# A change to a kernel

A Trainium2 kernel in raw Bass. Each change is traced through the code before it is run; then its result is given, and at the end why.

## The inputs

From the reference program:

~~~python
D_MODEL = 1024
BATCH = 1
SEQ = 256
DEPTH = 1
DEC_BATCH = 1
DEC_SEQ = 1024
PAST_LEN = 128
HEAD_DIM = 64
MIX_WIDTH = D_MODEL
ATTN_WIDTH = MIX_WIDTH // 2
GMLP_WIDTH = MIX_WIDTH - ATTN_WIDTH
N_ATTN_HEADS = ATTN_WIDTH // HEAD_DIM
N_GMLP_GROUPS = GMLP_WIDTH // HEAD_DIM
IN_PROJ_WIDTH = 3 * ATTN_WIDTH + 2 * GMLP_WIDTH
GMLP_CHUNK = 128
DILATED_BRANCHES = ((128, 1), (512, 4), (2048, 16))
ATTN_BLOCK = 64
N_REL_BUCKETS = 32
REL_MAX_DISTANCE = 1024
N_EXPERTS = 16
EC_CAPACITY_FACTOR = 2
D_FF_EXPERT = 2816
DEEPNORM_ALPHA = (2 * DEPTH) ** 0.25
DEEPNORM_BETA = (8 * DEPTH) ** -0.25
LN_EPS = 1e-5
kernel_name = 'hybrid_dilated_attn_gmlp_ec_moe_encoder'
_drawn_inputs = setup_inputs
def setup_inputs(seed: int = 0) -> dict:
    key = jax.random.key(seed)
    ks = jax.random.split(key, 20)
    f32 = jnp.float32
    nrm = lambda k, shape, s: jax.random.normal(k, shape, f32) * s
    return {
        'x_prompt': nrm(ks[0], (BATCH, SEQ, D_MODEL), 1.0),
        'x_sample': nrm(ks[1], (DEC_BATCH, DEC_SEQ, D_MODEL), 1.0),
        'rel_bias_table': nrm(ks[2], (N_REL_BUCKETS, N_ATTN_HEADS), 0.5),
        'w_in': nrm(ks[3], (DEPTH, D_MODEL, IN_PROJ_WIDTH), D_MODEL ** -0.5),
        'b_in': nrm(ks[4], (DEPTH, IN_PROJ_WIDTH), 0.02),
        'gmlp_ln_g': 1.0 + nrm(ks[5], (DEPTH, GMLP_WIDTH), 0.02),
        'gmlp_ln_b': nrm(ks[6], (DEPTH, GMLP_WIDTH), 0.02),
        'gmlp_w_s': nrm(ks[7], (DEPTH, N_GMLP_GROUPS, GMLP_CHUNK, GMLP_CHUNK), GMLP_CHUNK ** -0.5),
        'gmlp_b_s': 1.0 + nrm(ks[8], (DEPTH, N_GMLP_GROUPS, GMLP_CHUNK), 0.02),
        'w_out': nrm(ks[9], (DEPTH, MIX_WIDTH, D_MODEL), MIX_WIDTH ** -0.5 * DEEPNORM_BETA),
        'ln1_g': 1.0 + nrm(ks[10], (DEPTH, D_MODEL), 0.02),
        'ln1_b': nrm(ks[11], (DEPTH, D_MODEL), 0.02),
        'w_router': nrm(ks[12], (DEPTH, D_MODEL, N_EXPERTS), D_MODEL ** -0.5),
        'w_gate': nrm(ks[13], (DEPTH, N_EXPERTS, D_MODEL, D_FF_EXPERT), D_MODEL ** -0.5),
        'w_up': nrm(ks[14], (DEPTH, N_EXPERTS, D_MODEL, D_FF_EXPERT), D_MODEL ** -0.5),
        'w_down': nrm(ks[15], (DEPTH, N_EXPERTS, D_FF_EXPERT, D_MODEL), D_FF_EXPERT ** -0.5 * DEEPNORM_BETA),
        'ln2_g': 1.0 + nrm(ks[16], (DEPTH, D_MODEL), 0.02),
        'ln2_b': nrm(ks[17], (DEPTH, D_MODEL), 0.02),
    }
def setup_inputs(seed=0):
    import zlib
    import numpy as np
    out = dict(_drawn_inputs(seed))
    spreads = {}
    factors = {'b_in': 4.726,
     'gmlp_ln_g': 28.297,
     'gmlp_ln_b': 29.089,
     'gmlp_b_s': 32.613,
     'ln1_b': 2.676,
     'ln2_g': 8.137,
     'ln2_b': 8.21,
     'rel_bias_table': 5.874,
     'ln1_g': 2.688}
    for name, (base, spread) in spreads.items():
        noise = np.random.default_rng([zlib.crc32(name.encode()), seed]).standard_normal(out[name].shape)
        drawn = base * np.exp(spread * noise) if base else spread * noise
        out[name] = __import__('jax').numpy.asarray(drawn.astype(out[name].dtype))
    for name, factor in factors.items():
        out[name] = (out[name] * factor).astype(out[name].dtype)
    return out
~~~

## The kernel

This version passes the check below. Parts that the changes do not touch are left out, as marked.

~~~python
import math
from contextlib import ExitStack
import numpy as np
import concourse.bass as bass
from concourse import mybir
F32 = mybir.dt.float32
F32R = mybir.dt.float32r
U32 = mybir.dt.uint32
ALU = mybir.AluOpType
ACT = mybir.ActivationFunctionType
AX_X = mybir.AxisListType.X
P = 128
D = 1024
KT = D // P
L_PROMPT, L_SAMPLE = 256, 1024
TOKENS = L_PROMPT + L_SAMPLE
TILES = TOKENS // P
PT = L_PROMPT // P
HEADS, HD = 8, 64
AW = HEADS * HD
E_IN = 5 * AW
EXPERTS, FF = 16, 2816
FT = FF // P
CAP_P, CAP_S = 2 * L_PROMPT // EXPERTS, 2 * L_SAMPLE // EXPERTS
SLOTS = CAP_S + CAP_P
ALPHA = 2.0 ** 0.25
EPS = 1e-5
N_BUCKETS, MAX_DIST = 32, 1024
REL = 2 * L_SAMPLE
BIAS_W = L_SAMPLE - P + L_SAMPLE
MASKED = -1e30
CHUNK = 512
CHUNKS = [(c, min(CHUNK, FF - c)) for c in range(0, FF, CHUNK)]
NC = len(CHUNKS)
GU_UNITS = 44
UNITS = GU_UNITS + FT
RING = 20
SPLIT = 6
W_COLS = 256
UW = 1024
QUARTER = 256
FIN_RING = 4
def chunk_of(u):
    c = min(u // 8, NC - 1)
    nk = UW // CHUNKS[c][1]
    pair = (u - 8 * c) // 2
    return c, range(nk * pair, nk * pair + nk), u % 2
BATCH_ENDS = [11, 23, 35, 43, 55, 65]
NB = len(BATCH_ENDS)
FIRST_OF_BATCH = {end - (end - ([-1] + BATCH_ENDS)[i]) + 1: i for i, end in enumerate(BATCH_ENDS)}
CHUNK_END = [8 * c + 7 for c in range(NC - 1)] + [GU_UNITS - 1]
SHORT_BATCH = [min(i for i, b in enumerate(BATCH_ENDS) if b >= end) for end in CHUNK_END]
TURN_AT = [19, 27, 31, 39, 47, 51]
XS_TURN_AT = 55
LAST_SHORT_AT = 60
FIRST_UNITS = 5
FIN_AT = [16, 20, 25, 29, 34, 38, 43, 47, 52, 56]
def relative_rows():
    rel = (L_SAMPLE - 1) - np.arange(REL)
    half = N_BUCKETS // 2
    n = np.abs(rel)
    max_exact = half // 2
    large = max_exact + (np.log(np.maximum(n, 1) / max_exact) / np.log(MAX_DIST / max_exact)
                         * (half - max_exact)).astype(np.int32)
    bucket = np.where(rel > 0, half, 0) + np.where(n < max_exact, n, np.minimum(large, half - 1))
    count = sum(((n <= w // 2) & (n % d == 0)).astype(np.int64) for w, d in ((128, 1), (512, 4), (2048, 16)))
    rows = np.zeros((N_BUCKETS + 1, REL), np.float32)
    rows[bucket, np.arange(REL)] = 1.0
    rows[N_BUCKETS] = np.where(count > 0, np.log(np.maximum(count, 1)), MASKED)
    return rows
def build(nc, a, outs):
# ... lines 72 to 74 left out
    x1_d = nc.dram_tensor("x1_rows", (TOKENS, D), F32, kind="Internal").ap()
    acc_d = nc.dram_tensor("acc_rows", (TOKENS, D), F32, kind="Internal").ap()
    rel_d = nc.dram_tensor("rel_bias", (HEADS, REL), F32, kind="Internal").ap()
    def token_rows(prompt, sample, t):
        return prompt[0, t * P:(t + 1) * P, :] if t < PT else sample[0, (t - PT) * P:(t - PT + 1) * P, :]
    with ExitStack() as ctx:
        def sem(name):
            return ctx.enter_context(nc.semaphore(name))
        psum = ctx.enter_context(nc.psum_tensor("banks", [P, 8, 512], F32))
        HI, LO = 0, 1
        def place(name, start, *shape, dt=F32):
            with ExitStack() as alone:
                if start:
                    alone.enter_context(nc.sbuf_tensor(name + "_below", [P, start], F32))
                return alone.enter_context(nc.sbuf_tensor(name, [P, *shape], dt))[(slice(None),) * (1 + len(shape))]
# ... lines 90 to 109 left out
        def q_tile(et):
            return qT_first[:, et, :] if et < 3 else qT_last[:, 0, :]
# ... lines 112 to 136 left out
        top_val, top_idx, top_idf = top[:, 0, :], top[:, 1, :].bitcast(U32), top[:, 2, :]
# ... lines 138 to 140 left out
        idx = place("idx", 52896, 3, EXPERTS)[:, :, :].bitcast(U32)
# ... lines 142 to 158 left out
        ln2_g, ln2_b = ln2[:, 0, :], ln2[:, 1, :]
        rows_p = place("last_rows_short", 50112, QUARTER)
        fin = [place(f"fin{i}", at, D) for i, at in enumerate((43712, 46784, 51392, 45760))]
# ... lines 162 to 165 left out
        id4 = place("quarter_rows", 17408, P)
# ... lines 167 to 169 left out
        ident = place("ident", 52480, P)
# ... lines 171 to 209 left out
        s_top, s_topT, s_idx_long, s_idx = sem("top_ready"), sem("topT_done"), sem("idx_long_ready"), sem("idx_ready")
# ... lines 211 to 214 left out
        s_hT, s_hh, s_hp, s_hid = sem("hT_done"), sem("hT_high"), sem("hT_short"), sem("hT_low")
        s_gath, s_gath_p = sem("gathered"), sem("gathered_short")
        s_xsT, s_xsTp, s_xsH, s_xsL, s_xsP = sem("xsT_done"), sem("xsT_short_done"), sem("xs_high"), sem("xs_low"), sem("xs_short")
        s_ys, s_scat = sem("ys_ready"), sem("scattered")
        s_acc = [sem(f"acc_in{i}") for i in range(FIN_RING)]
        s_fst, s_frs, s_norm, s_fin = sem("fin_stats_done"), sem("fin_rstd"), sem("normalised"), sem("fin_ready")
        s_ln2, s_out = sem("ln2_in"), [sem(f"out_stored{i}") for i in range(FIN_RING)]
        s_rows15, s_res15, s_lfin = sem("last_rows_in"), sem("last_rows_out"), sem("last_ready")
        AHEAD = 2
        jobs = []
        for t in range(TILES + AHEAD):
            if t < TILES:
                jobs += [("xT", (t, i), "dve") for i in range(2)]
# ... lines 228 to 231 left out
        CH = [(0, 512), (512, 512), (1024, 256)]
        BLOCKS = [("gv", 4 * AW), ("gu", 3 * AW), ("v", 2 * AW), ("k", AW), ("q", 0)]
        WUNITS = [(name, half, c + half * W_COLS) for name, c in BLOCKS for half in range(AW // W_COLS)]
# ... lines 235 to 253 left out
        NU = len(units)
        glen = (L_PROMPT, L_SAMPLE)
        HU = NU // HEADS
        PIECES = [(0, L_PROMPT), (L_PROMPT, L_SAMPLE)]
        HIGH_STEPS = [(what, piece) for piece in range(2) for what in ("k again", "q", "k")]
        LOW_STEPS = [(what, piece) for piece in range(2) for what in ("q", "k")]
        gtile = (0, PT)
        def tile_at(i):
            return (i + PT) % TILES
        def pair(e, c):
            first = (7 * e + c) % 3 * 2
            return first, first + 1
        def short_bank(e, c):
            return 6 + (7 * e + c) % 2
        def xs_banks(e):
            return *pair(e - 1, NC - 2), pair(e - 1, NC - 1)[1], short_bank(e - 1, NC - 1)
        block = ctx.enter_context(nc.Block())
        def unit_src(e, u):
            if u < GU_UNITS:
                c, ks, kind = chunk_of(u)
                c0, n = CHUNKS[c]
                return (w_gate, w_up)[kind][e, ks[0] * P:(ks[-1] + 1) * P, c0:c0 + n].rearrange("(k p) f -> p k f", p=P)
            return w_down[e, (u - GU_UNITS) * P:(u - GU_UNITS + 1) * P, :]
        def unit_dst(n):
            if n % UNITS < GU_UNITS:
                return raw[:, n % RING, :].rearrange("p (k f) -> p k f", k=len(chunk_of(n % UNITS)[1]))
            return raw[:, n % RING, :]
        @block.sync
        def _(sp):
            def load_win(n):
                if n >= 2:
                    sp.wait_ge(s_wl, n - 1)
                c = WUNITS[n][2]
                sp.dma_start(win_raw[:, n % 2], w_in[:, c:c + W_COLS].rearrange("(k p) f -> p k f", p=P)).then_inc(s_win[n % 2], 16)
# ... lines 288 to 313 left out
            def load_relT(h):
                if h >= 2:
                    sp.wait_ge(s_scored, 10 * (h - 1))
                src = bass.AP(tensor=rel_d.tensor, offset=h * REL, ap=[[1, P], [1, BIAS_W]])
                sp.dma_start(relT[:, h % 2, :], src).then_inc(s_relT[h % 2], 16)
# ... lines 319 to 324 left out
            def load_x(t):
                if t >= 2:
                    sp.wait_ge(s_res, t - 1)
                sp.dma_start(x_again[:, t % 2], token_rows(a["x_prompt"], a["x_sample"], tile_at(t))).then_inc(s_xa[t % 2], 16)
# ... lines 329 to 344 left out
                sp.wait_ge(s_x1st[i], 32 * (TILES // 2))
            for u in range(RING):
                if u == 12:
                    sp.wait_ge(s_x1T, TILES)
                if u == 14:
                    sp.wait_ge(s_log, TILES)
                if u == 16:
                    sp.wait_ge(s_idx, 1)
                sp.dma_start(unit_dst(u), unit_src(0, u)).then_inc(s_unit_in[u], 16)
            for i, name in enumerate(("ln2_g", "ln2_b")):
                sp.dma_start(ln2[:, i, :], a[name][0:1, :].to_broadcast([P, D])).then_inc(s_ln2, 16)
            for n in range(RING, EXPERTS * UNITS):
                e, u = divmod(n - RING, UNITS)
# ... lines 358 to 361 left out
        def _(pe):
# ... lines 363 to 365 left out
            def job(name):
                n = jn[0]
                assert jobs[n][0] == name
                if n >= 8:
                    eng, c = jobs[n - 8][2], freed[n - 8]
                    if c > waited[eng]:
                        pe.wait_ge(s_free[eng], c)
                        waited[eng] = c
                jn[0] += 1
                return psum[:, n % 8, :], jobs[n][1]
            def three_parts(out, w_of, x_of, first, last_one):
                for n, (wp, xp) in enumerate(((HI, HI), (HI, LO), (LO, HI))):
                    last = nc.tensor.matmul(out, w_of(wp), x_of(xp), start=first and n == 0, stop=last_one and n == 2)
                return last
            def turn_x(t):
                pe.wait_ge(s_x[t], 16)
                for i in range(2):
                    bank, _ = job("xT")
                    for k in range(4):
                        last = nc.tensor.transpose(bank[:, k * P:(k + 1) * P], x_rows[:, t, (4 * i + k) * P:(4 * i + k + 1) * P], ident)
                    last.then_inc(s_job, 1)
            def rows_unit(name, w, t):
                bank, _ = job(name)
                for k in range(KT):
                    last = three_parts(bank[:, 0:W_COLS], lambda p: x_parts[:, p, k, t * P:(t + 1) * P],
                                       lambda p: w[:, p, k, :], k == 0, k == KT - 1)
                last.then_inc(s_job, 1)
# ... lines 393 to 498 left out
            def x1_transposes(t):
                pe.wait_ge(s_x1, t + 1)
                for k in range(KT):
                    last = nc.tensor.transpose(psum[:, 6 + k // 4, k % 4 * P:(k % 4 + 1) * P], x1[:, t % 2, k * P:(k + 1) * P], ident)
                last.then_inc(s_x1T, 1)
            def logit_parts(t):
                pe.wait_ge(s_x1Tc, t + 1)
                if t >= 1:
                    pe.wait_ge(s_affTc, t)
                for j in range(2):
                    for g in range(4):
                        last = nc.tensor.matmul(psum[32 * g:32 * g + 32, 1, 0:P], wr[:, 2 * g + j, :], x1T[:, t % 2, 2 * g + j, :],
                                                start=j == 0, stop=j == 1)
                last.then_inc(s_lp, 1)
            def logits(t):
                pe.wait_ge(s_lpc, t + 1)
                nc.tensor.matmul(psum[:, 1, 0:EXPERTS], lpart, addup, start=True, stop=True).then_inc(s_log, 1)
            def aff_transpose(t):
                pe.wait_ge(s_aff, t + 1)
                if t >= 1:
                    pe.wait_ge(s_affTc, t)
                nc.tensor.transpose(psum[:, 1, 0:P], aff[:, t % 2, :], ident).then_inc(s_affT, 1)
            for t in range(TILES + 1):
                if t < TILES:
# ... lines 523 to 530 left out
                    x1_transposes(t - 1)
                if t >= 1:
                    logit_parts(t - 1)
            logits(TILES - 1)
            aff_transpose(TILES - 1)
            pe.wait_ge(s_top, 1)
            nc.tensor.transpose(psum[:, 0, 0:80], top_val[0:80, :], ident[0:80, 0:80])
            nc.tensor.transpose(psum[:, 1, 0:80], top_idf[0:80, :], ident[0:80, 0:80])
            nc.tensor.transpose(psum[:, 2, 0:80], id4[0:80, :], ident[0:80, 0:80]).then_inc(s_topT, 1)
            def xs_transposes(e):
                banks = xs_banks(e)
                pe.wait_ge(s_gath, 16 * (e + 1))
                for k in range(KT):
                    last = nc.tensor.transpose(psum[:, banks[k // 4], k % 4 * P:(k % 4 + 1) * P], xs[:, k * P:(k + 1) * P], ident)
                last.then_inc(s_xsT, 1)
                if e % 4 == 0:
                    pe.wait_ge(s_gath_p, 16 * (e // 4 + 1))
                    for k in range(KT):
                        last = nc.tensor.transpose(psum[:, banks[2 + k // 4], k % 4 * P:(k % 4 + 1) * P], xs_p[:, k * P:(k + 1) * P], ident)
                    last.then_inc(s_xsTp, 1)
            pe.wait_ge(s_idx, 1)
            xs_transposes(0)
            def gate_up(e, u):
                c, ks, kind = chunk_of(u)
                n, slot, C = CHUNKS[c][1], (e * UNITS + u) % SPLIT, e * NC + c
                if c == NC - 1 and kind == 0:
                    return
                if ks[0] == 0 and (kind == 0 or c == NC - 1):
                    if c == 2 and e:
                        pe.wait_ge(s_ys, e)
                    elif c != 2 and C >= 3:
                        pe.wait_ge(s_hid, C - 2 if c > 2 else C - 1)
                        pe.wait_ge(s_hp, C - 2 if c > 2 else C - 1)
                both = c == NC - 1
                out = psum[:, pair(e, c)[0], :].rearrange("p (j f) -> p j f", j=2) if both else psum[:, pair(e, c)[kind], 0:n]
                for i, k in enumerate(ks):
                    w_hi, w_lo = (w_parts[:, part, slot - 1:slot + 1, i * n:(i + 1) * n] if both else w_parts[:, part, slot, i * n:(i + 1) * n]
                                  for part in (HI, LO))
                    nc.tensor.matmul(out, xs_parts[:, HI, k, :], w_hi, start=k == 0, stop=False)
                    nc.tensor.matmul(out, xs_parts[:, LO, k, :], w_hi, start=False, stop=False)
                    last = nc.tensor.matmul(out, xs_parts[:, HI, k, :], w_lo, start=False, stop=k == KT - 1)
                last.then_inc(s_unit, 2 if both else 1)
            def short_gate_up(e, end):
                first = BATCH_ENDS[BATCH_ENDS.index(end) - 1] + 1 if end != BATCH_ENDS[0] else 0
                if first == 0:
                    pe.wait_ge(s_xsP, e // 4 + 1)
                for u in range(first, end + 1, 2):
# ... lines 578 to 581 left out
                    elif ks[0] == 0 and c != 1 and e * NC + c >= 2:
                        pe.wait_ge(s_mul_p, e * NC + c - 1 if c else e * NC)
                    for i, k in enumerate(ks):
                        for g in range(4):
# ... lines 586 to 590 left out
            def hidden_transposes(e, c):
                C, n = e * NC + c, CHUNKS[c][1]
                gate_bank, up_bank = pair(e, c)
                pe.wait_ge(s_mul, C + 1)
                pe.wait_ge(s_mul_p, C + 1)
                for i in range(n // P):
                    nc.tensor.transpose(psum[:, gate_bank, i * P:(i + 1) * P], hid[:, c % 2, i * P:(i + 1) * P], ident)
                nc.tensor.transpose(psum[0:n // 4, up_bank, 0:P], hid_p[:, c % 2, 0:n // 4], ident).then_inc(s_hT, 1)
            def down(e, f):
                slot = (e * UNITS + GU_UNITS + f) % SPLIT
# ... lines 601 to 611 left out
            def short_down(e, end):
                first = BATCH_ENDS[BATCH_ENDS.index(end) - 1] + 1 - GU_UNITS
                if first == 0:
                    pe.wait_ge(s_mul_p, e * NC + NC - 1)
                pe.wait_ge(s_hp, e * NC + (end - GU_UNITS) // 4 + 1)
                for f in range(first, end - GU_UNITS + 1):
                    for g in range(4):
                        last = nc.tensor.matmul(psum[32 * g:32 * g + 32, short_bank(e, NC), 0:QUARTER], h_short[:, f, :],
                                                raw[:, (e * UNITS + GU_UNITS + f) % RING, g * QUARTER:(g + 1) * QUARTER],
                                                start=f == 0, stop=f == FT - 1)
                last.then_inc(s_raw, 1)
            for e in range(EXPERTS):
                pe.wait_ge(s_xsL, 2 * (e + 1))
                for u in range(UNITS):
                    pe.wait_ge(s_lo, e * UNITS + u + 1)
                    if u < GU_UNITS:
                        gate_up(e, u)
                    else:
                        down(e, u - GU_UNITS)
                    if u in TURN_AT:
                        hidden_transposes(e, TURN_AT.index(u))
                    if u == XS_TURN_AT and e < EXPERTS - 1:
                        pe.wait_ge(s_hid, e * NC + NC - 1)
                        pe.wait_ge(s_hp, e * NC + (NC if (e + 1) % 4 == 0 else NC - 1))
                        pe.wait_ge(s_mul_p, e * NC + NC)
                        xs_transposes(e + 1)
# ... lines 638 to 644 left out
        def _(act):
            act.dma_start(rowb, a["b_in"][0:1, 4 * AW:5 * AW].to_broadcast([P, AW])).then_inc(s_rowb, 16)
            act.dma_start(table[0:N_BUCKETS, :], a["rel_bias_table"]).then_inc(s_rel_in, 16)
            def split_win(u):
                act.wait_ge(s_win[u % 2], 16 * (u // 2 + 1))
                if u >= 2:
                    act.wait_ge(s_job, unit_jobs[u - 2])
                nc.scalar.copy(win_parts[:, HI, u % 2], win_raw[:, u % 2]).then_inc(s_wh, 1)
# ... lines 653 to 697 left out
            def split_high(step):
                h, (what, piece) = step // len(HIGH_STEPS), HIGH_STEPS[step % len(HIGH_STEPS)]
                c0, cn = PIECES[piece]
                here, cols = slice(HD * (h % 2), HD * (h % 2) + HD), slice(c0, c0 + cn)
                there = slice(HD - HD * (h % 2), 2 * HD - HD * (h % 2))
                if h >= 2 and step % len(HIGH_STEPS) == 0:
                    act.wait_ge(s_qk, HU * (h - 1))
                src = (q_tile(h // 2) if what == "q" else kT[:, h // 2, :])[here, cols]
                dst = (q_parts if what == "q" else k_high)[there if what == "k again" else here, h % 2, cols]
                nc.scalar.copy(dst, src).then_inc(s_sh, 1)
# ... lines 708 to 711 left out
            for n in range(NU + 3):
# ... lines 713 to 723 left out
                if n < NU:
                    L = glen[units[n][1]]
# ... lines 726 to 730 left out
            def cat_copy(t):
                if t >= 2:
                    act.wait_ge(s_mix, t - 1)
                tokens = slice(tile_at(t) * P, (tile_at(t) + 1) * P)
                nc.scalar.copy(catT[:, HI, t % 2, 0:4], attT[:, :, tokens])
                nc.scalar.copy(catT[:, HI, t % 2, 4:8], gmT[:, :, tokens]).then_inc(s_ch, 1)
# ... lines 737 to 760 left out
                    nc.scalar.mul(ax1[:, m % 2], x1[:, m % 2], ALPHA).then_inc(s_ax1, 1)
                    act.wait_ge(s_x1T, m + 1)
                    if m >= 2:
                        act.wait_ge(s_lp, m - 1)
                    nc.scalar.copy(x1T[:, m % 2], psum[:, 6:8, :].rearrange("p b (k c) -> p (b k) c", c=P)).then_inc(s_x1Tc, 1)
            def xs_copy(e):
                act.wait_ge(s_xsT, e + 1)
                banks = xs_banks(e)
                for b in range(2):
                    nc.scalar.copy(xs_parts[:, HI, 4 * b:4 * b + 4, :], psum[:, banks[b], :].rearrange("p (k c) -> p k c", k=4)).then_inc(s_xsH, 1)
                if e % 4 == 0:
                    act.wait_ge(s_xsTp, e // 4 + 1)
                    for b in range(2):
                        last = nc.scalar.copy(xs_short[:, 4 * b:4 * b + 4, :], psum[:, banks[2 + b], :].rearrange("p (k c) -> p k c", k=4))
                    last.then_inc(s_xsP, 1)
            def silu(e, c):
                n = CHUNKS[c][1]
                act.wait_ge(s_unit, e * UNITS + CHUNK_END[c] + 1)
                if e * NC + c >= 2:
                    act.wait_ge(s_mul, e * NC + c - 1)
                nc.scalar.activation(sg[:, c % 2, 0:n], psum[:, pair(e, c)[0], 0:n], ACT.Silu).then_inc(s_silu, 1)
            def silu_short(e, c):
                n4 = CHUNKS[c][1] // 4
                act.wait_ge(s_raw, e * NB + SHORT_BATCH[c] + 1)
                if e * NC + c >= 2:
                    act.wait_ge(s_mul_p, e * NC + c - 1)
                nc.scalar.activation(sg_p[:, c % 2, 0:n4], psum[:, short_bank(e, c), 0:n4], ACT.Silu).then_inc(s_silu_p, 1)
            def hidden_high(e, c):
                f0, nf = CHUNKS[c][0] // P, CHUNKS[c][1] // P
                gate_bank, up_bank = pair(e, c)
                act.wait_ge(s_hT, e * NC + c + 1)
                nc.scalar.copy(h_parts[:, HI, f0:f0 + nf, :], psum[:, gate_bank, 0:nf * P].rearrange("p (f s) -> p f s", s=P)).then_inc(s_hh, 1)
                if nf == 4:
                    nc.scalar.copy(h_short[:, f0:f0 + 4, :],
                                   psum[:, up_bank, 0:P].rearrange("p (f s) -> p f s", s=CAP_P)).then_inc(s_hp, 1)
                else:
                    quarters = psum[0:64, up_bank, 0:P].rearrange("p (f i s) -> p f i s", i=2, s=CAP_P)
                    nc.scalar.copy(h_short[0:64, f0:f0 + 2, :], quarters[:, :, 0, :])
                    nc.scalar.copy(h_short[64:P, f0:f0 + 2, :], quarters[:, :, 1, :]).then_inc(s_hp, 1)
            def ys_rows(e):
                act.wait_ge(s_unit, e * UNITS + UNITS)
                if e:
                    act.wait_ge(s_scat, e * 32)
                for half in range(2):
                    nc.scalar.activation(ys[:, 512 * half:512 * half + 512], psum[:, pair(e, NC)[half], :], ACT.Copy, scale=gates[:, 0, e:e + 1])
            def ys_short(e):
                act.wait_ge(s_raw, e * NB + NB)
                nc.scalar.activation(ys_p, psum[:, short_bank(e, NC), 0:QUARTER], ACT.Copy, scale=gates[:, 1, e:e + 1]).then_inc(s_ys, 1)
            def normalise(i):
                act.wait_ge(s_frs, i + 1)
                nc.scalar.activation(fin[i % FIN_RING], fin[i % FIN_RING], ACT.Identity,
                                     bias=nmr[:, i:i + 1], scale=rstd[:, i:i + 1]).then_inc(s_norm, 1)
            def store(i):
                act.wait_ge(s_fin, i + 1)
                act.dma_start(token_rows(out_prompt, out_sample, i), fin[i % FIN_RING]).then_inc(s_out[i % FIN_RING], 16)
            def unit_high(n):
                act.wait_ge(s_unit_in[n % RING], 16 * (n // RING + 1))
                if n >= SPLIT:
                    act.wait_ge(s_unit, n - SPLIT + 1)
                nc.scalar.copy(w_parts[:, HI, n % SPLIT, :], raw[:, n % RING, :]).then_inc(s_hi, 1)
# ... lines 821 to 847 left out
        def _(dve):
            chain = [0]
            def link(ins):
                chain[0] += 1
                ins.then_inc(s_dch, 1)
                dve.wait_ge(s_dch, chain[0])
            nc.vector.memset(table[N_BUCKETS:N_BUCKETS + 1, :], 1.0).then_inc(s_table1, 1)
            def gmlp_stats(t):
                dve.wait_ge(s_gelu, TILES + t + 1)
                if t:
                    dve.wait_ge(s_stat, t)
                link(nc.vector.bn_stats(stats[:, 0, :], vn[:, t, :]))
                nc.vector.bn_aggr(mv[:, t, :], stats[:, 0, :]).then_inc(s_stat, 1)
            def gmlp_norm(t):
                dve.wait_ge(s_rstd, t + 1)
                link(nc.vector.scalar_tensor_tensor(vn[:, t, :], vn[:, t, :], mv[:, t, 0:1], gln_g, ALU.subtract, ALU.mult))
                nc.vector.scalar_tensor_tensor(vn[:, t, :], vn[:, t, :], rstd[:, t:t + 1], gln_b, ALU.mult, ALU.add).then_inc(s_vn, 1)
            def low(out, whole, high):
                return nc.vector.tensor_tensor(out, whole, high.bitcast(F32), ALU.subtract)
            def split_win(u):
                dve.wait_ge(s_wh, u + 1)
                low(win_parts[:, LO, u % 2], win_raw[:, u % 2], win_parts[:, HI, u % 2]).then_inc(s_wl, 1)
# ... lines 870 to 922 left out
            def split_low(step):
                h, (what, piece) = step // len(LOW_STEPS), LOW_STEPS[step % len(LOW_STEPS)]
                c0, cn = PIECES[piece]
                here, cols = slice(HD * (h % 2), HD * (h % 2) + HD), slice(c0, c0 + cn)
                there = slice(HD - HD * (h % 2), 2 * HD - HD * (h % 2))
                dve.wait_ge(s_sh, len(HIGH_STEPS) * h + HIGH_STEPS.index((what, piece)) + 1)
                if what == "q":
                    low(q_parts[there, h % 2, cols], q_tile(h // 2)[here, cols], q_parts[here, h % 2, cols]).then_inc(s_sl, 1)
                else:
                    low(k_low[here, h % 2, cols], kT[here, h // 2, cols], k_high[here, h % 2, cols]).then_inc(s_sl, 1)
# ... lines 933 to 938 left out
            for n in range(NU + 7):
# ... lines 940 to 942 left out
                if n < NU:
                    h, g, qt = units[n]
                    L = glen[g]
# ... lines 946 to 971 left out
            def cat_low(t):
                dve.wait_ge(s_ch, t + 1)
                tokens = slice(tile_at(t) * P, (tile_at(t) + 1) * P)
                low(catT[:, LO, t % 2, 0:4], attT[:, :, tokens], catT[:, HI, t % 2, 0:4])
                low(catT[:, LO, t % 2, 4:8], gmT[:, :, tokens], catT[:, HI, t % 2, 4:8]).then_inc(s_catTc, 1)
# ... lines 977 to 1000 left out
            def link_res(ins, t):
                ins.then_inc(s_res, 1)
                dve.wait_ge(s_res, t + 1)
            def soft_max(t):
                dve.wait_ge(s_log, t + 1)
                if t:
                    dve.wait_ge(s_smx, t)
                link(nc.vector.reduce_max(lmx, psum[:, 1, 0:EXPERTS], AX_X))
                nc.vector.tensor_scalar(smx[:, t % 2:t % 2 + 1], lmx, -1.0, None, ALU.mult).then_inc(s_smx, 1)
            def soft_norm(t):
                dve.wait_ge(s_sexp, t + 1)
                if t >= 2:
                    dve.wait_ge(s_affT, t - 1)
                dve.wait_ge(s_aff, t) if t else dve.wait_ge(s_att, NU)
                link(nc.vector.reciprocal(rden[:, 0:1], ssum[:, t % 2:t % 2 + 1]))
                nc.vector.tensor_scalar(aff[:, t % 2, 0:EXPERTS], aff_e[:, t % 2], rden[:, 0:1], None, ALU.mult).then_inc(s_aff, 1)
            def aff_copy(t):
                dve.wait_ge(s_affT, t + 1)
                half, col = divmod(t, 4)
                dst = aff_a[32 * half:32 * half + EXPERTS, col * P:(col + 1) * P]
                nc.vector.tensor_copy(dst, psum[0:EXPERTS, 1, 0:P]).then_inc(s_affTc, 1)
            dve.wait_ge(s_ln1, 48)
            link(nc.vector.tensor_tensor(addup, ident[:, 0:EXPERTS], ident[:, 32:32 + EXPERTS], ALU.add))
            link(nc.vector.tensor_tensor(addup, addup, ident[:, 64:64 + EXPERTS], ALU.add))
            nc.vector.tensor_tensor(addup, addup, ident[:, 96:96 + EXPERTS], ALU.add).then_inc(s_addup, 1)
            cat_low(0)
            for k in range(KT):
# ... lines 1028 to 1030 left out
                low(wout_lo[:, k, :], wout[:, k, :], wout_hi[:, k, :]).then_inc(s_ol, 1)
            dve.wait_ge(s_ol, KT)
            link(nc.vector.memset(aff, 0.0))
            link(nc.vector.memset(top[0:80], 0.0))
            link(nc.vector.memset(aff_a[0:80, :], -1.0))
            lists = (aff_a, aff_b)
            def top_round(i, rows):
                cur, nxt = lists[i % 2], lists[(i + 1) % 2]
                v8 = top_val[0:rows, 8 * i:8 * i + 8]
                link(nc.vector.max(v8, cur[0:rows, :]))
                nc.vector.max_index(top_idx[0:rows, 8 * i:8 * i + 8], v8, cur[0:rows, :])
                link(nc.vector.match_replace(nxt[0:rows, :], v8, cur[0:rows, :], -1.0))
            LONG = TILES - PT
# ... lines 1044 to 1060 left out
            aff_copy(TILES - 1)
            for i in range(9, 12):
                top_round(i, 48)
            dve.wait_ge(s_affTc, TILES)
            for i in range(12, CAP_S // 8):
                top_round(i, 80)
            link(nc.vector.memset(id4[0:80, :], 0.0))
            link(nc.vector.tensor_copy(top_idf[0:80, :], top_idx[0:80, :]))
            mine = slice(CAP_S - CAP_P, CAP_S)
            for g in range(4):
                if g < 3:
                    nc.vector.tensor_copy(top_val[64:80, 32 * g:32 * g + 32], top_val[64:80, mine])
                nc.vector.tensor_scalar(id4[64:80, 32 * g:32 * g + 32], top_idf[64:80, mine], 4.0, float(g), ALU.mult, ALU.add)
            nc.vector.tensor_copy(top_idf[64:80, 0:CAP_P], top_idf[64:80, mine])
            v1, i1, v2, i2 = top_val[0:EXPERTS, :], top_idf[0:EXPERTS, :], second[0:EXPERTS, 0, :], second[0:EXPERTS, 1, :]
            won = first_wins[0:EXPERTS, :]
            nc.vector.tensor_scalar(i2, top_idf[32:48, ::-1], float(L_PROMPT + L_SAMPLE // 2), None, ALU.add)
            nc.vector.tensor_scalar(i1, i1, float(L_PROMPT), None, ALU.add)
            link(nc.vector.tensor_copy(v2, top_val[32:48, ::-1]))
            nc.vector.tensor_tensor(won, v1, v2, ALU.is_ge)
            link(nc.vector.tensor_tensor(i1, i1, i2, ALU.subtract))
            nc.vector.tensor_tensor(v1, v1, v2, ALU.max)
            link(nc.vector.tensor_tensor(i1, i1, won, ALU.mult))
            nc.vector.tensor_tensor(i1, i1, i2, ALU.add).then_inc(s_top, 1)
            dve.wait_ge(s_topT, 1)
            nc.vector.tensor_copy(idx[:, 0, :], psum[:, 1, 0:EXPERTS]).then_inc(s_idx_long, 1)
            nc.vector.tensor_copy(idx[:, 1, :], psum[:, 1, 64:64 + EXPERTS])
            for g in range(2):
                nc.vector.tensor_copy(gates[:, g, :], psum[:, 0, 64 * g:64 * g + EXPERTS])
            nc.vector.tensor_copy(idx[:, 2, :], psum[:, 2, 64:80])
            for g in range(4):
                nc.vector.tensor_scalar(idx_four[32 * g:32 * g + 32, :], psum[32 * g:32 * g + 32, 2, 64 + g:80:4], -float(g), 0.25,
                                        ALU.add, ALU.mult)
            nc.vector.tensor_scalar(out_idx[:, 0:1], psum[:, 1, EXPERTS - 1:EXPERTS], -float(L_PROMPT), None, ALU.add).then_inc(s_idx, 1)
            def xs_low(e):
                for b in range(2):
                    ks = slice(4 * b, 4 * b + 4)
                    dve.wait_ge(s_xsH, 2 * e + b + 1)
                    low(xs_parts[:, LO, ks, :], psum[:, xs_banks(e)[b], :].rearrange("p (k c) -> p k c", k=4), xs_parts[:, HI, ks, :]).then_inc(s_xsL, 1)
            def hidden(e, c):
                n = CHUNKS[c][1]
                dve.wait_ge(s_silu, e * NC + c + 1)
                dve.wait_ge(s_unit, e * UNITS + CHUNK_END[c] + 1)
                if e * NC + c >= 2:
                    dve.wait_ge(s_hT, e * NC + c - 1)
                up = psum[:, pair(e, c)[0], n:2 * n] if c == NC - 1 else psum[:, pair(e, c)[1], 0:n]
                nc.vector.tensor_tensor(hid[:, c % 2, 0:n], sg[:, c % 2, 0:n], up, ALU.mult).then_inc(s_mul, 1)
            def hidden_short(e, c):
                n4 = CHUNKS[c][1] // 4
                dve.wait_ge(s_silu_p, e * NC + c + 1)
                if e * NC + c >= 2:
                    dve.wait_ge(s_hT, e * NC + c - 1)
                nc.vector.tensor_tensor(hid_p[:, c % 2, 0:n4], sg_p[:, c % 2, 0:n4], psum[:, short_bank(e, c), n4:2 * n4], ALU.mult).then_inc(s_mul_p, 1)
            def hidden_low(e, c):
                f0, nf = CHUNKS[c][0] // P, CHUNKS[c][1] // P
                dve.wait_ge(s_hh, e * NC + c + 1)
                low(h_parts[:, LO, f0:f0 + nf, :], psum[:, pair(e, c)[0], 0:nf * P].rearrange("p (f s) -> p f s", s=P),
                    h_parts[:, HI, f0:f0 + nf, :]).then_inc(s_hid, 1)
            def final_stats(i):
                t = fin[i % FIN_RING]
                dve.wait_ge(s_acc[i % FIN_RING], 16 * (i // FIN_RING + 1))
                if i:
                    dve.wait_ge(s_fst, i)
                for j in range(2):
                    ins = nc.vector.bn_stats(fin_stats[:, j, :], t[:, j * 512:(j + 1) * 512])
                link(ins)
                nc.vector.bn_aggr(mv[:, i, :], fin_stats).then_inc(s_fst, 1)
            def final_affine(i):
                if i == 0:
                    dve.wait_ge(s_ln2, 32)
                dve.wait_ge(s_norm, i + 1)
                t = fin[i % FIN_RING]
                link(nc.vector.tensor_tensor(t, t, ln2_g, ALU.mult))
                nc.vector.tensor_tensor(t, t, ln2_b, ALU.add).then_inc(s_fin, 1)
            for e in range(EXPERTS):
                for u in range(UNITS):
# ... lines 1137 to 1146 left out
                    if u - 7 in TURN_AT:
                        hidden_low(e, TURN_AT.index(u - 7))
                    if u == XS_TURN_AT + 8 and e < EXPERTS - 1:
                        xs_low(e + 1)
                    if e == EXPERTS - 1 and u in FIN_AT:
                        final_stats(FIN_AT.index(u))
                    if e == EXPERTS - 1 and u - 8 in FIN_AT:
                        final_affine(FIN_AT.index(u - 8))
            def last_stats(rows, count, mv_t):
                for j in range(2):
                    ins = nc.vector.bn_stats(fin_stats[0:count, j, :], rows[0:count, j * 512:(j + 1) * 512])
                link(ins)
                link(nc.vector.bn_aggr(mv_t, fin_stats[0:count]))
                dve.sem_inc(s_fst, 1)
            def last_norm(rows, count, g, ready):
                r = rows[0:count, :]
                link(nc.vector.scalar_tensor_tensor(r, r, mv[0:count, g, 0:1], ln2_g[0:count], ALU.subtract, ALU.mult))
                dve.wait_ge(s_frs, ready)
                nc.vector.scalar_tensor_tensor(r, r, rstd[0:count, g:g + 1], ln2_b[0:count], ALU.mult, ALU.add).then_inc(s_lfin, 1)
            dve.wait_ge(s_rows15, 32)
            dve.wait_ge(s_fst, TILES)
            dve.wait_ge(s_norm, TILES)
            dve.wait_ge(s_raw, EXPERTS * NB)
            dve.wait_ge(s_out[3], 16 * ((TILES - 3 + FIN_RING - 1) // FIN_RING))
            for g in range(4):
                on = slice(32 * g, 32 * g + 32)
# ... lines 1173 to 1186 left out
        def _(pool):
            chain = [0]
            def link(ins):
                chain[0] += 1
                ins.then_inc(s_pool, 1)
                pool.wait_ge(s_pool, chain[0])
            nc.gpsimd.memset(ident, 0.0).then_inc(s_ident, 1)
            link(nc.gpsimd.memset(half_neg, -0.5))
            pool.wait_ge(s_ident, 1)
            nc.gpsimd.affine_select(out=ident, in_=ident, compare_op=ALU.not_equal, fill=1.0, base=0,
                                    pattern=[[-1, P]], channel_multiplier=1).then_inc(s_ident, 1)
            def rstds(lo, hi):
                for n in range(lo, hi):
                    t = n % TILES
                    pool.wait_ge(s_stat, n + 1)
                    if n:
                        pool.wait_ge(s_rstd, n)
                    link(nc.gpsimd.tensor_scalar(veps, mv[:, t, 1:2], EPS, None, ALU.add))
                    nc.gpsimd.tensor_tensor(rstd[:, t:t + 1], veps, half_neg, ALU.pow).then_inc(s_rstd, 1)
            rstds(0, 2 * TILES)
            acc_q = acc_d.rearrange("t (q c) -> (t q) c", q=4)
            def rows_at(g, e, count):
                return bass.IndirectOffsetOnAxis(ap=idx[0:count, g, e:e + 1], axis=0)
            def gather(e):
                pool.indirect_dma_start(xs, None, x1_d, rows_at(0, e, P)).then_inc(s_gath, 16)
                if e % 4 == 0:
                    if e == 0:
                        pool.wait_ge(s_idx, 1)
                    pool.indirect_dma_start(xs_p, None, x1_d,
                                            bass.IndirectOffsetOnAxis(ap=idx_four[:, e // 4:e // 4 + 1], axis=0)).then_inc(s_gath_p, 16)
            for i in range(2):
                pool.wait_ge(s_x1st[i], 32 * (TILES // 2))
            pool.wait_ge(s_idx_long, 1)
            gather(0)
            pool.wait_ge(s_xsT, 1)
            gather(1)
            for e in range(EXPERTS - 1):
                pool.wait_ge(s_ys, e + 1)
                pool.indirect_dma_start(acc_d, rows_at(0, e, P), ys, None, compute_op=ALU.add).then_inc(s_scat, 16)
                pool.indirect_dma_start(acc_q, rows_at(2, e, P), ys_p, None, compute_op=ALU.add).then_inc(s_scat, 16)
                pool.wait_ge(s_scat, e * 32 + 32)
                pool.wait_ge(s_xsT, e + 2)
                if e < EXPERTS - 2:
                    gather(e + 2)
            pool.indirect_dma_start(xs, None, acc_d, rows_at(0, EXPERTS - 1, P)).then_inc(s_rows15, 16)
            pool.indirect_dma_start(rows_p, None, acc_q, rows_at(2, EXPERTS - 1, P)).then_inc(s_rows15, 16)
            def fetch(i):
                pool.dma_start(fin[i % FIN_RING], acc_d[i * P:(i + 1) * P, :]).then_inc(s_acc[i % FIN_RING], 16)
            def final_rstd(n, t, rows):
                pool.wait_ge(s_fst, n + 1)
                if n:
                    pool.wait_ge(s_frs, n)
                link(nc.gpsimd.tensor_scalar(veps[0:rows], mv[0:rows, t, 1:2], EPS, None, ALU.add))
                return nc.gpsimd.tensor_tensor(rstd[0:rows, t:t + 1], veps[0:rows], half_neg[0:rows], ALU.pow)
            for i in range(FIN_RING):
                fetch(i)
            for i in range(TILES):
                link(final_rstd(i, i, P))
                nc.gpsimd.tensor_scalar(nmr[:, i:i + 1], mv[:, i, 0:1], rstd[:, i:i + 1], -1.0, ALU.mult, ALU.mult).then_inc(s_frs, 1)
                if 2 <= i < TILES - FIN_RING + 2:
                    pool.wait_ge(s_out[(i - 2) % FIN_RING], 16 * ((i - 2) // FIN_RING + 1))
                    fetch(i - 2 + FIN_RING)
            final_rstd(TILES, 1, CAP_P).then_inc(s_frs, 1)
            for i in range(FIN_RING):
                pool.wait_ge(s_out[i], 16 * ((TILES - i + FIN_RING - 1) // FIN_RING))
            pool.wait_ge(s_lfin, 1)
            pool.indirect_dma_start(out_prompt[0], rows_at(1, EXPERTS - 1, CAP_P), xs_p[0:CAP_P, :], None).then_inc(s_res15, 16)
            final_rstd(TILES + 1, 0, CAP_S).then_inc(s_frs, 1)
            pool.wait_ge(s_lfin, 2)
            pool.indirect_dma_start(out_sample[0], bass.IndirectOffsetOnAxis(ap=out_idx[:, 0:1], axis=0), xs, None).then_inc(s_res15, 16)
            pool.wait_ge(s_res15, 32)
NAMES = ["x_prompt", "x_sample", "rel_bias_table", "w_in", "b_in", "gmlp_ln_g", "gmlp_ln_b", "gmlp_w_s", "gmlp_b_s",
         "w_out", "ln1_g", "ln1_b", "w_router", "w_gate", "w_up", "w_down", "ln2_g", "ln2_b"]
def kernel(**inputs):
# ... lines 1261 to 1265 left out
    for name in NAMES + list(constants):
        x = constants[name] if name in constants else np.ascontiguousarray(inputs[name])
        arrays["in_" + name] = x
        aps[name] = nc.dram_tensor("in_" + name, x.shape, mybir.dt.from_np(x.dtype), kind="ExternalInput").ap()
    outs = [nc.dram_tensor(n, (1, length, D), F32, kind="ExternalOutput").ap()
# ... lines 1271 to 1275 left out
~~~

## The check

Each version is built for the chip and then run in the instruction-level simulator with its race detector on. The run must end, and the outputs must be finite and agree with the reference within bounds. A version can fail by a data race, a semaphore race, a deadlock, NaN or inf, wrong values, a read of memory that it has not written, or a refusal by the build. The simulator fills memory that was never written with NaN and refuses most reads of bytes that still belong to an earlier tile.

## Change 1, to the kernel above

~~~diff
--- before.py
+++ after.py
@@ -54,6 +54,7 @@
 XS_TURN_AT = 55
 LAST_SHORT_AT = 60
 FIRST_UNITS = 5
+BEFORE_GATHER = 10
 FIN_AT = [16, 20, 25, 29, 34, 38, 43, 47, 52, 56]
 def relative_rows():
     rel = (L_SAMPLE - 1) - np.arange(REL)
@@ -218,6 +219,7 @@
         s_ys, s_scat = sem("ys_ready"), sem("scattered")
         s_acc = [sem(f"acc_in{i}") for i in range(FIN_RING)]
         s_fst, s_frs, s_norm, s_fin = sem("fin_stats_done"), sem("fin_rstd"), sem("normalised"), sem("fin_ready")
+        s_fin_last = sem("fin_last_ready")
         s_ln2, s_out = sem("ln2_in"), [sem(f"out_stored{i}") for i in range(FIN_RING)]
         s_rows15, s_res15, s_lfin = sem("last_rows_in"), sem("last_rows_out"), sem("last_ready")
         AHEAD = 2
@@ -348,6 +350,8 @@
                     sp.wait_ge(s_x1T, TILES)
                 if u == 14:
                     sp.wait_ge(s_log, TILES)
+                if u == BEFORE_GATHER:
+                    sp.wait_ge(s_gath, 16)
                 if u == 16:
                     sp.wait_ge(s_idx, 1)
                 sp.dma_start(unit_dst(u), unit_src(0, u)).then_inc(s_unit_in[u], 16)
@@ -534,15 +538,18 @@
             logits(TILES - 1)
             aff_transpose(TILES - 1)
             pe.wait_ge(s_top, 1)
+            nc.tensor.transpose(psum[:, 1, 0:80], top_idf[0:80, :], ident[0:80, 0:80]).then_inc(s_topT, 1)
+            pe.wait_ge(s_top, 2)
             nc.tensor.transpose(psum[:, 0, 0:80], top_val[0:80, :], ident[0:80, 0:80])
-            nc.tensor.transpose(psum[:, 1, 0:80], top_idf[0:80, :], ident[0:80, 0:80])
+            nc.tensor.transpose(psum[:, 3, 0:80], top_idf[0:80, :], ident[0:80, 0:80])
             nc.tensor.transpose(psum[:, 2, 0:80], id4[0:80, :], ident[0:80, 0:80]).then_inc(s_topT, 1)
             def xs_transposes(e):
                 banks = xs_banks(e)
                 pe.wait_ge(s_gath, 16 * (e + 1))
                 for k in range(KT):
                     last = nc.tensor.transpose(psum[:, banks[k // 4], k % 4 * P:(k % 4 + 1) * P], xs[:, k * P:(k + 1) * P], ident)
-                last.then_inc(s_xsT, 1)
+                    if k % 4 == 3:
+                        last.then_inc(s_xsT, 1)
                 if e % 4 == 0:
                     pe.wait_ge(s_gath_p, 16 * (e // 4 + 1))
                     for k in range(KT):
@@ -621,8 +628,10 @@
                                                 start=f == 0, stop=f == FT - 1)
                 last.then_inc(s_raw, 1)
             for e in range(EXPERTS):
-                pe.wait_ge(s_xsL, 2 * (e + 1))
+                pe.wait_ge(s_xsL, 2 * e + 1)
                 for u in range(UNITS):
+                    if u < 8 and chunk_of(u)[1][0] == KT // 2 and u % 2 == 0:
+                        pe.wait_ge(s_xsL, 2 * e + 2)
                     pe.wait_ge(s_lo, e * UNITS + u + 1)
                     if u < GU_UNITS:
                         gate_up(e, u)
@@ -764,9 +773,9 @@
                         act.wait_ge(s_lp, m - 1)
                     nc.scalar.copy(x1T[:, m % 2], psum[:, 6:8, :].rearrange("p b (k c) -> p (b k) c", c=P)).then_inc(s_x1Tc, 1)
             def xs_copy(e):
-                act.wait_ge(s_xsT, e + 1)
                 banks = xs_banks(e)
                 for b in range(2):
+                    act.wait_ge(s_xsT, 2 * e + b + 1)
                     nc.scalar.copy(xs_parts[:, HI, 4 * b:4 * b + 4, :], psum[:, banks[b], :].rearrange("p (k c) -> p k c", k=4)).then_inc(s_xsH, 1)
                 if e % 4 == 0:
                     act.wait_ge(s_xsTp, e // 4 + 1)
@@ -811,7 +820,10 @@
                 nc.scalar.activation(fin[i % FIN_RING], fin[i % FIN_RING], ACT.Identity,
                                      bias=nmr[:, i:i + 1], scale=rstd[:, i:i + 1]).then_inc(s_norm, 1)
             def store(i):
-                act.wait_ge(s_fin, i + 1)
+                if i < TILES - 1:
+                    act.wait_ge(s_fin, i + 1)
+                else:
+                    act.wait_ge(s_fin_last, 1)
                 act.dma_start(token_rows(out_prompt, out_sample, i), fin[i % FIN_RING]).then_inc(s_out[i % FIN_RING], 16)
             def unit_high(n):
                 act.wait_ge(s_unit_in[n % RING], 16 * (n // RING + 1))
@@ -1064,14 +1076,7 @@
             dve.wait_ge(s_affTc, TILES)
             for i in range(12, CAP_S // 8):
                 top_round(i, 80)
-            link(nc.vector.memset(id4[0:80, :], 0.0))
             link(nc.vector.tensor_copy(top_idf[0:80, :], top_idx[0:80, :]))
-            mine = slice(CAP_S - CAP_P, CAP_S)
-            for g in range(4):
-                if g < 3:
-                    nc.vector.tensor_copy(top_val[64:80, 32 * g:32 * g + 32], top_val[64:80, mine])
-                nc.vector.tensor_scalar(id4[64:80, 32 * g:32 * g + 32], top_idf[64:80, mine], 4.0, float(g), ALU.mult, ALU.add)
-            nc.vector.tensor_copy(top_idf[64:80, 0:CAP_P], top_idf[64:80, mine])
             v1, i1, v2, i2 = top_val[0:EXPERTS, :], top_idf[0:EXPERTS, :], second[0:EXPERTS, 0, :], second[0:EXPERTS, 1, :]
             won = first_wins[0:EXPERTS, :]
             nc.vector.tensor_scalar(i2, top_idf[32:48, ::-1], float(L_PROMPT + L_SAMPLE // 2), None, ALU.add)
@@ -1082,9 +1087,17 @@
             nc.vector.tensor_tensor(v1, v1, v2, ALU.max)
             link(nc.vector.tensor_tensor(i1, i1, won, ALU.mult))
             nc.vector.tensor_tensor(i1, i1, i2, ALU.add).then_inc(s_top, 1)
+            mine = slice(CAP_S - CAP_P, CAP_S)
+            link(nc.vector.memset(id4[0:80, :], 0.0))
+            for g in range(4):
+                if g < 3:
+                    nc.vector.tensor_copy(top_val[64:80, 32 * g:32 * g + 32], top_val[64:80, mine])
+                nc.vector.tensor_scalar(id4[64:80, 32 * g:32 * g + 32], top_idf[64:80, mine], 4.0, float(g), ALU.mult, ALU.add)
             dve.wait_ge(s_topT, 1)
             nc.vector.tensor_copy(idx[:, 0, :], psum[:, 1, 0:EXPERTS]).then_inc(s_idx_long, 1)
-            nc.vector.tensor_copy(idx[:, 1, :], psum[:, 1, 64:64 + EXPERTS])
+            nc.vector.tensor_copy(top_idf[64:80, 0:CAP_P], top_idf[64:80, mine]).then_inc(s_top, 1)
+            dve.wait_ge(s_topT, 2)
+            nc.vector.tensor_copy(idx[:, 1, :], psum[:, 3, 64:64 + EXPERTS])
             for g in range(2):
                 nc.vector.tensor_copy(gates[:, g, :], psum[:, 0, 64 * g:64 * g + EXPERTS])
             nc.vector.tensor_copy(idx[:, 2, :], psum[:, 2, 64:80])
@@ -1150,7 +1163,7 @@
                         xs_low(e + 1)
                     if e == EXPERTS - 1 and u in FIN_AT:
                         final_stats(FIN_AT.index(u))
-                    if e == EXPERTS - 1 and u - 8 in FIN_AT:
+                    if e == EXPERTS - 1 and u - 8 in FIN_AT[:-1]:
                         final_affine(FIN_AT.index(u - 8))
             def last_stats(rows, count, mv_t):
                 for j in range(2):
@@ -1218,14 +1231,14 @@
                 pool.wait_ge(s_x1st[i], 32 * (TILES // 2))
             pool.wait_ge(s_idx_long, 1)
             gather(0)
-            pool.wait_ge(s_xsT, 1)
+            pool.wait_ge(s_xsT, 2)
             gather(1)
             for e in range(EXPERTS - 1):
                 pool.wait_ge(s_ys, e + 1)
                 pool.indirect_dma_start(acc_d, rows_at(0, e, P), ys, None, compute_op=ALU.add).then_inc(s_scat, 16)
                 pool.indirect_dma_start(acc_q, rows_at(2, e, P), ys_p, None, compute_op=ALU.add).then_inc(s_scat, 16)
                 pool.wait_ge(s_scat, e * 32 + 32)
-                pool.wait_ge(s_xsT, e + 2)
+                pool.wait_ge(s_xsT, 2 * (e + 2))
                 if e < EXPERTS - 2:
                     gather(e + 2)
             pool.indirect_dma_start(xs, None, acc_d, rows_at(0, EXPERTS - 1, P)).then_inc(s_rows15, 16)
@@ -1246,6 +1259,10 @@
                 if 2 <= i < TILES - FIN_RING + 2:
                     pool.wait_ge(s_out[(i - 2) % FIN_RING], 16 * ((i - 2) // FIN_RING + 1))
                     fetch(i - 2 + FIN_RING)
+            t = fin[(TILES - 1) % FIN_RING]
+            pool.wait_ge(s_norm, TILES)
+            link(nc.gpsimd.tensor_tensor(t, t, ln2_g, ALU.mult))
+            nc.gpsimd.tensor_tensor(t, t, ln2_b, ALU.add).then_inc(s_fin_last, 1)
             final_rstd(TILES, 1, CAP_P).then_inc(s_frs, 1)
             for i in range(FIN_RING):
                 pool.wait_ge(s_out[i], 16 * ((TILES - i + FIN_RING - 1) // FIN_RING))
~~~

### Trace

1. Hunks in order.
   - `BEFORE_GATHER = 10`: a constant.
   - `s_fin_last`: a new semaphore.
   - SP waits `s_gath >= 16` before unit 10.
   - PE splits the index transposes. Bank 1 comes first (`s_topT` 1); after `s_top` 2 come banks 0, 3 and 2 (`s_topT` 2).
   - `xs_transposes` increments `s_xsT` at k=3 and k=7.
   - PE enters an expert at `s_xsL >= 2e+1` and waits for 2e+2 later.
   - `xs_copy` waits for `s_xsT` per half.
   - `store(9)` waits for `s_fin_last`.
   - DVE moves the `id4`, `top_val[64:80]` and `top_idf[64:80]` work after the first `s_top`. `idx[:,1]` now reads bank 3.
   - DVE drops `final_affine(9)`.
   - Pool's `s_xsT` thresholds double.
   - Pool performs the last affine on `fin[1]`.

2. Can SP's new wait hang? `gather(0)` needs both `s_x1st` counts and `s_idx_long`. Neither printed chain needs unit 10. `s_gath` reaches 16 from gather 0 alone, because gather 1 follows `s_xsT >= 2`, which itself follows PE's wait for 16. Units 0 to 9 are already issued, so the first five units can still be split. No cycle appears.

3. First index transpose. DVE links `top_idf[0:80]` from `top_idx`, computes rows 0:16, and increments `s_top` to 1. PE reads all 80 rows of `top_idf`. Meanwhile DVE writes `id4` and `top_val[64:80]` and only reads `top_idf`. It overwrites `top_idf[64:80,0:32]` after `dve.wait_ge(s_topT, 1)`, so PE has finished reading. The `memset` of `id4` is linked before its four scalar writes.

4. Second set. The `top_idf` copy raises `s_top` to 2 behind the earlier `id4` and `top_val` writes in DVE's strict FIFO. PE then fills banks 0, 3 and 2. DVE has already copied bank 1 columns 0:16 and waits for `s_topT` 2. Bank 3 columns 64:80 hold the rearranged short rows. `out_idx` reads bank 1 column 15, which still holds long expert 15. `xs_transposes(0)` overwrites bank 1 only after `pe.wait_ge(s_idx, 1)`. Values and order agree.

5. Does `gather(0)` overwrite something kept alive longer? After `s_idx_long`, `top`, `id4` and `ident` are still read by PE. The placements of `xs` and `top` are left out; this overlap cannot be settled. The start of `id4` at 17408 would fall in ring slot 17 if `raw` starts at 0, consistent with the wait for `s_idx` at u=16. The printed lines show no collision.

6. Counts of `s_xsT`. Expert 0 gives 1 and 2; expert e ends at 2e+2. Pool needs 2 before gather 1, and for loop e it needs `2 * (e + 2)`, meaning expert e+1 is turned. At e=0 this is 4; at e=14 it is 32, the total for 16 experts. `xs_copy` needs 1 and 2 for e=0, and 31 and 32 for e=15. All are correct. ACT reads the first half's bank while PE writes the second, a different bank.

7. Which k does the reduced wait cover? Chunk 0 has n=512, so `nk` is 2. Units 0 and 1 use k=0,1; units 2 and 3 use k=2,3; unit 4 uses k=4,5. `xs_low` half 0 supplies k=0..3. The new wait fires at u=4 before k=4 is read. The SBUF operand is therefore ready in each case.

8. The wait at expert entry also covered PSUM reads. Which banks does gate/up write during units 0 to 3? `xs_banks(e)` takes its first two from `pair(e - 1, NC - 2)`. NC is 6, so the term is 7(e-1)+4 = 7e-3, congruent to 7e modulo 3. `pair(e, 0)` uses 7e too. They are the same two banks. For e=0 they are 0 and 1; for e=1, 7%3=1 gives 2 and 3; for e=15, 105%3=0 gives 0 and 1.

9. Follow e=0. Half 0 of the transposed x sits in bank 0 and half 1 in bank 1. `s_xsL` 1 means DVE has read bank 0. Unit 0 has kind 0 and writes bank 0 safely. Unit 1 has kind 1, so `out` is `psum[:, pair(e, c)[kind], 0:n]`, which is bank 1. At that point ACT may be running `xs_copy` half 1 and DVE may be running
   `low(xs_parts[:, LO, ks, :], psum[:, xs_banks(e)[b], :]...)`
   with b=1, both reading bank 1. The only wait that proves the DVE read complete is `s_xsL >= 2`, now placed before unit 4. Units 1 and 3 write bank 1 before it.

10. Does another wait close this? `gate_up` waits for nothing at C=0. `s_gath_p` and the short transposes delay PE but do not depend on the half-1 readers. The other wait is `s_lo >= u+1`. It would close the gap if DVE issued `xs_low(0)` before the low split of unit 1. Those DVE lines are left out. `FIRST_UNITS = 5` suggests that five units are split before the first x halves, in which case `s_lo` 2 says nothing about half 1. An early start of PE on half 0 also pays only in that order.

11. Later experts. `xs_low(e + 1)` is issued at u=63. If the low split of a unit is made in its own trip, `s_lo` for unit 1 of e+1 follows both halves in DVE's queue and orders the bank. A split five units ahead would have passed unit 1 already. The exact call is left out, so expert 0 is the firmer case. The Trainium skill's PSUM page says engines on one bank and quadrant at once raise a collision and corrupt reads; a matmul overwriting unread half 1 is also a plain data race.

12. Last affine. Pool waits for `s_norm` 10, then links the multiply by `ln2_g` and adds `ln2_b`, all in SBUF float32. Are the `ln2` rows in? Pool has waited for earlier `s_out`, those stores waited for `s_fin`, and DVE waited for `s_ln2 >= 32` before the first affine. That chain orders the load. `store(9)` waits for `s_fin_last`. Its last buffer is `fin[1]`; the DVE tail waits for `s_out[3] >= 32`, as before. The tail waits for `s_norm`, not for the removed `s_fin` increment, so no cycle forms.

13. Weighing: the counts, index values and last affine close. The remaining fault is bank `pair(e,0)[1]`, written by unit 1 with only half 0's release behind it. It is met first at expert 0, provided the unprinted DVE order has early unit splits before `xs_low(0)`, which the constant suggests. The forecast is a data race on that bank, with uncertainty from the missing lines.

Verdict before the run: it fails with a data race (chance of passing: 30 in 100).

### Result

The version failed with a data race.

~~~text
PsumBankConflict: PSUM bank conflict (core 0): PE WRITE(banks) and the earlier Activation READ(banks) both use PSUM bank 1, partitions 0-31, and nothing orders them: the earlier instruction is Activation instruction #374 and engine PE is only synchronized with Activation instructions through #373.
Prior Instruction I-20064 : ACT TensorCopy wait:S[xsT_done]>=2 out=[dt.float32r@xs_parts_set+512:[[2048, 128], [1, 512]]] in=[dt.float32@banks_set+512:[[4096, 128], [1, 512]]]  update:S[xs_high]++1
Current Instruction I-5975 :  PE Matmult wait:S[unit_low]>=2 out=[dt.float32@banks_set+512:[[4096, 128], [1, 512]]] in=[dt.float32r@w_parts_set+1024:[[12288, 128], [1, 512]], dt.float32r@xs_parts_set:[[2048, 128], [1, 128]]] start_tensor_calc=True stop_tensor_calc=False tile_size=(128, 128) tile_position=(0, 0) 
~~~

## Trying a fix

Step 9 found it. Activation #374, waiting on xsT_done>=2, is expert 0's half-1 copy from bank 1; the PE Matmult waiting on unit_low>=2 is unit 1. Half 0's release need only cover Activation #373. Unit 1 needs s_xsL of 2e+2 for every expert.

~~~diff
--- before.py
+++ after.py
@@ -631,5 +631,5 @@
                 pe.wait_ge(s_xsL, 2 * e + 1)
                 for u in range(UNITS):
-                    if u < 8 and chunk_of(u)[1][0] == KT // 2 and u % 2 == 0:
+                    if u == 1:
                         pe.wait_ge(s_xsL, 2 * e + 2)
                     pe.wait_ge(s_lo, e * UNITS + u + 1)
~~~

Unit 0 writes only the half-0 bank and reads k=0,1, so 2e+1 suffices there. Before unit 1, 2e+2 proves the second xs_low done, and through s_xsH the Activation copy too; it also covers units 2 to 7. The original waited for the same total before unit 0, so no new cycle arises. The risk left is a hidden second fault, chiefly in the last affine on Pool, whose neighbouring tail lines are left out. Chance of passing: 84 in 100.

The patched version passed the check.

The pass confirms that the wait before unit 1 orders both readers of bank 1; the patched version was not run on a chip. It cures the fault. Only unit 0 keeps its early start. "for every expert" is a guess: for later experts, left-out lines may already order unit 1 through `s_lo`. At expert 0, the wait could stay at unit 4 with half 1 in a bank that units 0 to 3 do not write. The last affine was not tested alone.

## Why change 1 failed

The deciding rule is in the message and in the Trainium skill's PSUM page: accesses by two engines to one bank and quadrant must be ordered. Before the change, `pe.wait_ge(s_xsL, 2 * (e + 1))` stood ahead of every unit, so both halves had been read out of PSUM before any gate or up matmul. On a chip, not run, an overlap raises a collision with wrong reads, and an early matmul can overwrite half 1.

The trace in hindsight. The forecast was right. Steps 8 to 10 decided it and hold. Step 10 rested on left-out DVE lines and the guess from `FIRST_UNITS = 5`; the run confirms that at expert 0 `s_lo` does not close the gap. Step 11 left later experts open, and they stay open: the patched version waits before unit 1 in every expert, so its pass does not show whether they needed it. The placement doubt in step 5 about `gather(0)` raised no report in the patched version.

To carry over. When a wait is split so that a consumer starts on the first half, check not only the operands it reads but also the PSUM banks it writes: the old wait may also have released the second half's bank.
